# A change to a kernel

A Trainium2 kernel in raw Bass. Each change is traced through the code before it is run; then its result is given, and at the end why.

## The inputs

From the reference program:

~~~python
D_MODEL = 1024
BATCH = 1
SEQ = 512
DEPTH = 1
N_META = 16
BLOCK = 128
N_PAD = BLOCK - N_META
HG_HEADS = 4
HG_DK = 128
HG_DV = 128
HG_WIDTH = HG_HEADS * HG_DK
AT_QHEADS = 8
AT_KVHEADS = 2
AT_GROUP = AT_QHEADS // AT_KVHEADS
AT_HDIM = 64
AT_WIDTH = AT_QHEADS * AT_HDIM
AT_KV_WIDTH = AT_KVHEADS * AT_HDIM
WINDOW = 128
IN_COLS = 4 * HG_WIDTH + AT_WIDTH + 2 * AT_KV_WIDTH + 2 * D_MODEL
PK_HEADS = 8
N_KEYS = 128
N_EXPERTS = N_KEYS * N_KEYS
D_QUERY = 256
D_HALF = D_QUERY // 2
TOPK = 16
TOK_BLOCK = 256
EPS = 1e-6
kernel_name = "hybrid_hgrn2_swa_sink_peer_block"
_drawn_inputs = setup_inputs
def setup_inputs(seed: int = 0) -> dict:
    key = jax.random.key(seed)
    ks = jax.random.split(key, 17)
    f32 = jnp.float32
    nrm = lambda k, shape, s: jax.random.normal(k, shape, f32) * s
    return {
        "x": nrm(ks[0], (BATCH, SEQ, D_MODEL), 1.0),
        "meta_tokens": nrm(ks[1], (N_META, D_MODEL), 1.0),
        "mix_norm_g": 1.0 + nrm(ks[2], (DEPTH, D_MODEL), 0.02),
        "w_in": nrm(ks[3], (DEPTH, D_MODEL, IN_COLS), D_MODEL ** -0.5),
        "b_gate": nrm(ks[4], (DEPTH, 2 * D_MODEL), 0.02),
        "hg_lb_logits": nrm(ks[5], (DEPTH + 1, HG_WIDTH), 0.1),
        "hg_norm_g": 1.0 + nrm(ks[6], (DEPTH, HG_HEADS * HG_DV), 0.02),
        "attn_sinks": nrm(ks[7], (DEPTH, AT_QHEADS), 0.5),
        "w_branch_hg": nrm(ks[8], (DEPTH, HG_HEADS * HG_DV, D_MODEL), (HG_HEADS * HG_DV) ** -0.5),
        "w_branch_attn": nrm(ks[9], (DEPTH, AT_WIDTH, D_MODEL), AT_WIDTH ** -0.5),
        "w_out": nrm(ks[10], (DEPTH, D_MODEL, D_MODEL), D_MODEL ** -0.5),
        "ffn_norm_g": 1.0 + nrm(ks[11], (DEPTH, D_MODEL), 0.02),
        "peer_w_q": nrm(ks[12], (DEPTH, D_MODEL, PK_HEADS * D_QUERY), D_MODEL ** -0.5),
        "peer_subkeys": nrm(ks[13], (DEPTH, PK_HEADS, 2, N_KEYS, D_HALF), D_HALF ** -0.5),
        "peer_u": nrm(ks[14], (DEPTH, N_EXPERTS, D_MODEL), D_MODEL ** -0.5),
        "peer_v": nrm(ks[15], (DEPTH, N_EXPERTS, D_MODEL), 0.5),
        "final_norm_g": 1.0 + nrm(ks[16], (D_MODEL,), 0.02),
    }
def setup_inputs(seed=0):
    import zlib
    import numpy as np
    out = dict(_drawn_inputs(seed))
    spreads = {}
    factors = {'b_gate': 4.14, 'hg_norm_g': 2.715, 'attn_sinks': 61.629, 'final_norm_g': 8.19}
    for name, (base, spread) in spreads.items():
        noise = np.random.default_rng([zlib.crc32(name.encode()), seed]).standard_normal(out[name].shape)
        drawn = base * np.exp(spread * noise) if base else spread * noise
        out[name] = __import__('jax').numpy.asarray(drawn.astype(out[name].dtype))
    for name, factor in factors.items():
        out[name] = (out[name] * factor).astype(out[name].dtype)
    return out
~~~

## The kernel

This version passes the check below. Parts that the changes do not touch are left out, as marked.

~~~python
from contextlib import ExitStack
import concourse.bass as bass
from concourse import mybir
F32 = mybir.dt.float32
F32R = mybir.dt.float32r
U32 = mybir.dt.uint32
ALU = mybir.AluOpType
ACT = mybir.ActivationFunctionType
AX_X = mybir.AxisListType.X
P = 128
D = 1024
DC = D // P
TOK = 512
TT = TOK // P
META = 16
LEN = META + TOK
EPS = 1e-6
HH = 4
CH = 32
HALF = CH // 2
NCH = TOK // CH
# ... lines 22 to 33 left out
STARTS = [sum(PAIRS[:a]) for a in range(TOP)]
# ... lines 35 to 47 left out
DENSE = TOK - P
# ... lines 49 to 64 left out
SLOTS = 4
ITEMS_FIRST = SLOTS
DOTS = 32
FIN_AT = NK - 6
GATES_TURN = 24
GATES_HG = 24
# ... lines 71 to 77 stand in the diff
EARLY = 2 * P
SPLIT = (("hi", "hi"), ("hi", "lo"), ("lo", "hi"))
def need(eng, semaphore, value):
    if not (isinstance(value, int) and value <= 0):
        eng.wait_ge(semaphore, value)
def gates_before(n):
    return GATES_TURN + TT * GATES_HG + GATES_MID + min(GATES_AT, GATES_AT * 2 * n // (2 * HEADS + 1))
# ... lines 85 to 96 left out
    def done(self, ins):
        self.eng.wait_ge(self.sem, self.mark(ins))
    def until(self, count):
        self.eng.wait_ge(self.sem, count)
def build(nc, xT, x, params, sinks, ffn_g, final_g, wstream, uT, u, v, gates_dram, out):
    ctx = ExitStack()
    with ctx:
        BASE = 16512
        def at(name, shape, dt, offset):
            return nc.alloc_sbuf_tensor_at(name, shape, dt, offset=BASE + offset)
        def sem(name):
            return ctx.enter_context(nc.semaphore(name))
        C, A, B, Z, G0, RING, E, X = 0, 8192, 41984, 58880, 105344, 138112, 162688, 179584
        ident = at("ident", [P, P], F32, C)
        ones = at("ones", [P, P], F32, C + 512)
        iota = at("iota", [P, P], F32, C + 1024)
        bandmask = at("bandmask", [P, KEYS], F32, C + 1536)
        chunkmask = at("chunkmask", [P, CH], F32, C + 2624)
        par = at("par", [P, 36], F32, C + 2752)
        sink = at("sink", [P, AQ], F32, C + 2944)
        eps = at("eps", [P, 1], F32, C + 2976)
        lbw = at("lbw", [P, 6, HH], F32, C + 3008)
        rowstat = at("rowstat", [P, 3, TT], F32, C + 3104)
        atstat = at("atstat", [P, 3, 2], F32, C + 3168)
        ecol = at("ecol", [P, HH, NCH], F32, C + 3200)
        sd = at("sd", [P, TOK], F32, C + 3456)
        rstd = at("rstd", [P, TOK], F32, C + 5504)
        meta_sd = at("meta_sd", [META, 2], F32, C + 7552)
        mix_g, hg_g = par[:, 0:8], par[:, 8:12]
# ... lines 126 to 128 left out
        xt = at("xt", [P, DC, LEN], F32, B)
        xsq = at("xsq", [P, DC, LEN], F32, G0)
        zm = at("zm", [P, Z_META, LEN], F32, Z)
        zr = at("zr", [P, Z_REST, TOK], F32, Z + Z_META * LEN * 4)
        f_z, v_z, ak_z, av_z = zm[:, 0:4], zm[:, 4:8], zm[:, 8], zm[:, 9]
        q_z, og_z, aq_z = zr[:, 0:4], zr[:, 4:8], zr[:, 8:12]
        gates = at("gates", [P, N_GATE, TOK], F32, G0)
        raw = at("raw", [P, 2, D], F32, RING)
        w = {k: at("w" + k, [P, 2, D], F32R, RING + 8192 + i * 8192) for i, k in enumerate(("hi", "lo"))}
        decay = at("decay", [P, HH, LEN], F32, B)
        inv = at("inv", [P, HH, LEN], F32, B + 8448)
        starts = at("starts", [P, HH, LEN], F32, B + 8448)
        kk = at("kk", [P, HH, LEN], F32, E)
        qi = at("qi", [P, HH, TOK], F32, E + 8448)
        knat = at("knat", [P, TT, 512], F32, Z)
        vnat = at("vnat", [P, TT, 512], F32, X + 12288)
        znat = at("znat", [META, Z_META, P], F32, X + 20480)
        vmeta = znat[:, 4:8, :].rearrange("p h d -> p (h d)")
        avmeta = znat[:, 9, :]
        kmeta = at("kmeta", [META, 512], F32, X + 25600)
        avnat = at("avnat", [P, TT, P], F32, X + 27648)
        atsc = at("atsc", [P, 2, KEYS + 8], F32, X)
        atp = at("atp", [P, 2, KEYS + 8], F32, X + 2240)
# ... lines 152 to 161 stand in the diff
        mtmp = at("mtmp", [P, 2, 2, TOK], F32, B)
        held = {c: {k: at(f"held{c}{k}", [P, D], F32R, o + i * 4096) for i, k in enumerate(("hi", "lo"))}
                for c, o in zip(HELD, (B, B + 8192, E + 36864))}
        acc = at("acc", [P, TT, D], F32, Z + Z_META * LEN * 4 + 8192)
        ynat = at("ynat", [P, TT, D], F32, E)
        ffn_row = at("ffn_row", [P, D], F32, E + 32768)
        ysq = at("ysq", [P, 2, D], F32, A)
        hT = {k: at("hT" + k, [P, DC, TOK], F32R, G0 + i * 16384) for i, k in enumerate(("hi", "lo"))}
        keys = {k: at("keys" + k, [P, RS, NK], F32R, E + 16384 + i * 8192) for i, k in enumerate(("hi", "lo"))}
        q2 = {k: at("q2" + k, [P, 2, TOK], F32R, A + i * 4096) for i, k in enumerate(("hi", "lo"))}
# ... lines 172 to 191 left out
        gidx = at("gidx", [P, P], U32, C + 3456)
        dots = at("dots", [P, P], F32, C + 3968)
        pick_w = at("pick_w", [P, P], F32, C + 4480)
        col_g = at("col_g", [P, DENSE], F32, C + 4992)
# ... lines 196 to 210 left out
        fin_g = at("fin_g", [P, D], F32, G0 + 16384)
        fin_sq = at("fin_sq", [P, D], F32, G0 + 20480)
        def stored_act(n):
            s = n % LAG
            return act0[:, s] if s < 18 else act1[:, s - 18] if s < 36 else act2[s - 36][:]
# ... lines 216 to 223 stand in the diff
            u_hi u_lo v_hi v_lo u_mm gelu_ok prod_ok aw_hi aw_ok v_mm o2_mm o2_out item_ok dots_gelu dots_ok
            fss_ok fsd_ok fin_ok stored"""
        S = {n: sem(n) for n in names.split()}
        w_in, g_store, u_in, v_in, gm_in = ([sem(f"{n}{k}") for k in range(2)] for n in ("w_in", "g_store", "u_in", "v_in", "gm_in"))
        row_in = [sem(f"row_in{s}") for s in range(SLOTS)]
# ... lines 229 to 235 left out
        def key_step(c, a):
            return step_f[:].rearrange("p t (h c) a -> p t h c a", c=2)[:, :, :, c, a:a + 1].to_broadcast([P, TT, RH, TOP])
        @block.sync
        def _(sp):
# ... lines 240 to 247 left out
            sp.dma_start(sink[:], sinks.to_broadcast([P, AQ])).then_inc(S["sink_in"], 16)
# ... lines 249 to 265 left out
            def next_v(m):
                need(sp, S["v_lo"], m - 1)
                sp.dma_start(vraw[:, m % 2, :], v[m * P:(m + 1) * P]).then_inc(v_in[m % 2], 16)
            def next_gates(g):
                need(sp, S["prod_ok"], (g - 1) * GRP)
# ... lines 271 to 288 left out
            for m in range(NK):
# ... lines 290 to 295 left out
                if m == NPAIR + 2:
                    sp.wait_ge(S["u_mm"], NK)
                    sp.dma_start(fin_g[:], final_g.to_broadcast([P, D])).then_inc(S["fin_in"], 16)
# ... lines 299 to 302 left out
        @block.gpsimd
        def _(pool):
            chain = Chain(pool, poo)
            pool.memset(ones[:], 1.0)
            pool.memset(eps[:], EPS)
# ... lines 308 to 314 stand in the diff
            chain.done(pool.affine_select(out=bandmask[:, 0:P], in_=bandmask[:, 0:P], compare_op=ALU.is_gt,
                                          fill=HIDDEN, base=0, pattern=[[1, P]], channel_multiplier=-1))
            chain.done(pool.affine_select(out=bandmask[:, P:BAND], in_=bandmask[:, P:BAND], compare_op=ALU.is_ge,
                                          fill=HIDDEN, base=0, pattern=[[-1, P]], channel_multiplier=1))
            for r in range(P // CH):
                band = chunkmask[r * CH:(r + 1) * CH, :]
                chain.done(pool.affine_select(out=band, in_=band, compare_op=ALU.is_ge, fill=0.0,
                                              base=0, pattern=[[1, CH]], channel_multiplier=-1))
            pool.sem_inc(S["consts"], 1)
            def split_lo(n, k, dst):
                pool.wait_ge(S["w_hi"], n + 1)
                pool.tensor_tensor(dst["lo"], raw[:, k, :], dst["hi"].bitcast(F32), ALU.subtract).then_inc(S["w_lo"], 1)
# ... lines 327 to 330 left out
            def scale_blocks(first, last, dst, shift, copied, ok):
                with pool.Fori(first // 2, last // 2, 1) as it:
                    for k in range(2):
                        own = dst[:, bass.ds(it * 2 + (k - shift), 1)]
                        split_lo(it * 2 + (k + 2), k, slot(k))
                        pool.wait_ge(S[copied], it * 2 + (k + 1 - (T_GATE if dst is gates else 0)))
                        pool.tensor_tensor(own, own, rstd[:].unsqueeze(1), ALU.mult).then_inc(S[ok], 1)
            split_lo(2, 0, slot(0))
            pool.wait_ge(S["rstd_ok"], 1)
            for k in range(2):
# ... lines 341 to 343 left out
                own = zm[:, k:k + 1, META:LEN]
                pool.tensor_tensor(own, own, rstd[:].unsqueeze(1), ALU.mult).then_inc(S["z_out"], 1)
# ... lines 346 to 349 left out
            scale_blocks(T_GATE, T_BRANCH, gates, T_GATE, "gate_copied", "gate_out")
# ... lines 351 to 390 left out
        def transposed_src(n):
            dst = transposed_dst(n)
# ... lines 393 to 396 left out
        def _(act):
            def split_hi(n, k, dst=None):
# ... lines 399 to 403 left out
                act.activation(w["hi"][:, k, :] if dst is None else dst, raw[:, k, :], ACT.Copy).then_inc(S["w_hi"], 1)
# ... lines 405 to 407 left out
            act.activation(w["hi"][:, 0, 0:EARLY], raw[:, 0, 0:EARLY], ACT.Copy).then_inc(S["early_hi"], 1)
            act.wait_ge(S["par_in"], 16)
            for c in range(DC):
                act.wait_ge(xt_in[c], 16)
                act.activation(y["hi"][:, c, :], xt[:, c, :], ACT.Copy, scale=mix_g[:, c:c + 1]).then_inc(S["yhi_ok"], 1)
                if c == 0:
                    act.wait_ge(w_in[0], 16)
                    act.activation(w["hi"][:, 0, EARLY:D], raw[:, 0, EARLY:D], ACT.Copy).then_inc(S["w_hi"], 1)
                if c == 3:
                    split_hi(1, 1)
            for c in range(DC):
                act.activation(xsq[:, c, :], xt[:, c, :], ACT.Square).then_inc(S["xsq_ok"], 1)
            act.wait_ge(S["w_used"], 1)
            act.activation(zm[:, 0, META:LEN], ps[:, 0, :], ACT.Copy).then_inc(S["z_copied"], 1)
# ... lines 422 to 425 left out
            act.activation(sd[:], ps[:, 4, :], ACT.Sqrt, bias=eps[:], scale=1.0 / D).then_inc(S["sd_ok"], 1)
            def meta_out(it, k, own):
                act.activation(znat[:, own, :], ps[0:META, 2 + k:3 + k, 0:P],
                               ACT.Copy, scale=meta_sd[:, 1:2]).then_inc(S["zn_out"], 1)
            def z_pair(it, dst, shift, meta):
                for k in range(2):
                    own = bass.ds(it * 2 + (k - shift), 1)
                    act.wait_ge(S["w_used"], it * 2 + (k + 1))
                    if meta:
                        meta_out(it, k, own)
                    act.activation(dst[:, own, META:LEN] if meta else dst[:, own, :], ps[:, k:k + 1, :], ACT.Copy
                                   ).then_inc(S["z_copied"], 1)
                    split_hi(it * 2 + (k + 2), k)
            def z_tiles(first, last, dst, shift, meta):
                with act.Fori(first // 2, last // 2, 1) as it:
                    z_pair(it, dst, shift, meta)
            def gate_out(t):
                act.wait_ge(S["w_used"], T_GATE + t + 1)
                act.activation(gates[:, t, :], ps[:, 2 + t % 2, :], ACT.Copy).then_inc(S["gate_copied"], 1)
                split_hi(T_GATE + t + 2, t % 2)
            act.wait_ge(S["w_used"], 2)
            act.activation(zm[:, 1, META:LEN], ps[:, 1, :], ACT.Copy).then_inc(S["z_copied"], 1)
            split_hi(3, 1)
            act.wait_ge(S["meta_ok"], 1)
            for k in range(2):
                meta_out(0, k, slice(k, k + 1))
            act.wait_ge(S["lb_max"], 1)
            act.activation(lbw[:, 3:5], lbw[:, 1:3], ACT.Exp).then_inc(S["lb_exp"], 1)
            z_pair(1, zm, 0, True)
            act.wait_ge(S["mt_mm"], 1)
            act.activation(f_z[:, :, 0:META], ps[:, 4, 0:HH * META].rearrange("p (h t) -> p h t", h=HH),
                           ACT.Copy).then_inc(S["mt_out"], 1)
            act.wait_ge(S["mt_out"], 1)
            act.wait_ge(S["z_out"], 4)
            act.activation(f_z, f_z, ACT.Sigmoid).then_inc(S["f_sig"], 1)
            z_tiles(4, 8, zr, 4, False)
            z_tiles(8, 14, zm, 4, True)
            act.wait_ge(S["mt_mm"], 2)
            act.activation(ak_z[:, 0:META], ps[:, 5, 0:META], ACT.Copy).then_inc(S["mt_out"], 1)
            z_tiles(14, N_Z, zr, 10, False)
            for n in range(1, 10, 2):
                act.wait_ge(S["tr_mm"], n + 1)
                act.activation(transposed_dst(n), transposed_src(n), ACT.Copy).then_inc(S["tr_out_s"], 1)
            for t in gate_blocks_done(0, GATES_TURN):
# ... lines 470 to 489 stand in the diff
                need(act, S["atr_mm"], p)
                for s in range(2):
                    act.activation(atp[:, s, lo:KEYS + 1], atsc[:, s, lo:KEYS + 1], ACT.Exp, bias=atstat[:, 0, s:s + 1],
                                   accum_out=atstat[:, 1, s:s + 1]).then_inc(S["aexp"], 1)
            def turned(p):
                lo = P if p < 4 else 0
                act.wait_ge(S["atr_mm"], p + 1)
                need(act, S["apv_mm"], p)
                act.activation(atpT[:, :, lo:BAND], ps[:, 4:6, lo:BAND], ACT.Copy).then_inc(S["atr_out"], 1)
                act.activation(atpTm[:], ps[0:META, 4:6, BAND:BAND + P], ACT.Copy).then_inc(S["atr_out"], 1)
            def attention_hi(tt):
                act.wait_ge(S["apv_mm"], 4 * (tt + 1))
                act.activation(oat["hi"][:, :, tt * P:(tt + 1) * P],
                               ps[:, tt % 2, :].rearrange("p (c t) -> p c t", c=4), ACT.Copy).then_inc(S["oat_hi"], 1)
            for i in range(HEADS + 1):
# ... lines 505 to 507 left out
                    turned(i - 1)
                if i < HEADS:
                    exponentials(i)
                if i == HEADS:
                    attention_hi(TT - 1)
                for t in gate_blocks_done(gates_before(i), gates_before(i + 1)):
# ... lines 514 to 520 stand in the diff
                    act.wait_ge(S["gate_out"], t + 1)
                    act.activation(gates[:, t, :], gates[:, t, :], ACT.Sigmoid, bias=b_gate[:, t:t + 1]
                                   ).then_inc(S["gate_sig"], 1)
            for c in range(2):
                gate_sigmoids(c)
            act.wait_ge(S["asc_mm"], HEADS)
            act.dma_start(ffn_row[:], ffn_g.to_broadcast([P, D])).then_inc(S["ffn_in"], 16)
            act.dma_start(acc[:], x.rearrange("(t p) d -> p t d", p=P)).then_inc(S["acc_in"], 16)
            for c in range(DC):
# ... lines 530 to 533 left out
                act.activation(m["hi"][:, c, :], mtmp[:, c % 2, 0, :], ACT.Copy).then_inc(S["m_hi"], 1)
            def split_keys(k):
                split_hi(T_KEYS + k, k, keys["hi"][:, k * RH:(k + 1) * RH, :].rearrange("p r n -> p (r n)"))
            def mean_square(tt):
                act.wait_ge(S["acc_ok"], 2 * tt + 2)
                act.activation(ysq[:, tt % 2, :], acc[:, tt, :], ACT.Square,
                               accum_out=rowstat[:, 0, tt:tt + 1]).then_inc(S["ss_ok"], 1)
                act.wait_ge(S["ss_ok"], tt + 1)
                act.activation(rowstat[:, 1, tt:tt + 1], rowstat[:, 0, tt:tt + 1], ACT.Sqrt, bias=eps[:],
                               scale=1.0 / D).then_inc(S["ysd_ok"], 1)
            def turned_hi(tt):
                for n in (2 * tt, 2 * tt + 1):
                    act.wait_ge(S["ht_mm"], n + 1)
                    act.activation(turned_hT("hi", n), ps[:, n, :].rearrange("p (c t) -> p c t", c=4), ACT.Copy
# ... lines 548 to 564 left out
            def u_split(n, k):
                act.wait_ge(u_in[k], (n - k) * 8 + 16)
                need(act, S["u_mm"], n - 1)
                act.activation(uw["hi"][:, k, :], uraw[:, k, :], ACT.Copy).then_inc(S["u_hi"], 1)
            for n in range(RS + 1):
# ... lines 570 to 572 left out
                if n < RS:
                    act.wait_ge(S["w_used"], T_KEYS + n + 1)
                    need(act, S["s_mm"], n - 1)
                    act.activation(q2["hi"][:, n % 2, :], ps[:, n % 2, :], ACT.Copy).then_inc(S["q_hi"], 1)
                    if T_WQ + n + 2 < N_TILES:
                        split_hi(T_WQ + n + 2, n % 2)
                if n >= 1:
                    act.wait_ge(S["s_mm"], n)
                    need(act, S["s_used"], n - 2)
                    act.activation(score[:, (n - 1) % 2], ps[:, 2 + (n - 1) % 2, :].rearrange("p (t n) -> p t n", t=TT),
                                   ACT.Copy).then_inc(S["s_out"], 1)
# ... lines 584 to 592 left out
            def squares(tt):
                act.activation(fin_sq[:], acc[:, tt, :], ACT.Square, accum_out=rowstat[:, 0, tt:tt + 1]).then_inc(S["fss_ok"], 1)
            def spread(tt):
                act.wait_ge(S["fss_ok"], tt + 1)
                act.activation(rowstat[:, 1, tt:tt + 1], rowstat[:, 0, tt:tt + 1], ACT.Sqrt, bias=eps[:],
                               scale=1.0 / D).then_inc(S["fsd_ok"], 1)
            def v_split(m):
                act.wait_ge(v_in[m % 2], m // 2 * 16 + 16)
                need(act, S["v_mm"], m - 1)
                act.activation(vw["hi"][:, m % 2, :], vraw[:, m % 2, :], ACT.Copy).then_inc(S["v_hi"], 1)
            def weight_hi(m):
                act.wait_ge(S["prod_ok"], m + 1)
                need(act, S["v_mm"], m - 1)
                act.activation(act_w["hi"][:, m % 2, :], prod[:, m % 2, :], ACT.Copy).then_inc(S["aw_hi"], 1)
            for n in range(U_TOP):
                if n == 2:
                    act.wait_ge(S["tops_ok"], RS)
                    act.activation(top_f[:], top_i[:], ACT.Copy).then_inc(S["topf_ok"], 1)
# ... lines 611 to 613 left out
                if n == SUMS_I:
                    act.wait_ge(S["isum_mm"], 1)
                    act.activation(ei[:], grid(ps[:, 6, :]), ACT.Copy).then_inc(S["ei_ok"], 1)
                if n == SUMS_J:
                    act.wait_ge(S["jsum_mm"], 1)
                    act.activation(ej[:], grid(ps[:, 7, :]), ACT.Copy).then_inc(S["ej_ok"], 1)
                if n == TURN_J:
                    act.wait_ge(S["gate_mm"], 1)
                    act.activation(col_g[:], ps[:, 4, 0:DENSE], ACT.Copy).then_inc(S["col_ok"], 1)
# ... lines 623 to 679 left out
        def _(dve):
# ... lines 681 to 697 left out
            ins.then_inc(S["lb_max"], 1)
# ... lines 699 to 703 left out
            dve.reciprocal(meta_sd[:, 1:2], meta_sd[:, 0:1]).then_inc(S["meta_ok"], 1)
            dve.wait_ge(S["sd_ok"], 2)
            dve.reciprocal(rstd[:], sd[:]).then_inc(S["rstd_ok"], 1)
            dve.wait_ge(S["lb_exp"], 1)
            chain.done(dve.tensor_tensor(lbw[:, 1], lbw[:, 3], lbw[:, 4], ALU.add))
            chain.done(dve.reciprocal(lbw[:, 2], lbw[:, 1]))
            chain.done(dve.tensor_tensor(lbw[:, 0], lbw[:, 3], lbw[:, 2], ALU.mult))
            chain.done(dve.tensor_scalar(lbw[:, 5], lbw[:, 0], -1.0, 1.0, ALU.mult, ALU.add))
            dve.wait_ge(S["f_sig"], 1)
            for h in range(HH):
                ins = dve.tensor_scalar(f_z[:, h, :], f_z[:, h, :], lbw[:, 5, h:h + 1], lbw[:, 0, h:h + 1],
                                        ALU.mult, ALU.add)
            chain.done(ins)
            chain.done(dve.tensor_scalar(kk[:], f_z, -1.0, 1.0, ALU.mult, ALU.add))
# ... lines 718 to 722 left out
            chain.done(dve.tensor_tensor_scan(flat(decay[:]), flat(f_z), flat(starts[:]), 0.0, ALU.mult, ALU.add))
            chain.done(dve.tensor_scalar(decay[:], decay[:], TINY, None, ALU.max))
            chain.done(dve.reciprocal(inv[:], decay[:]))
            chunks = lambda ap: ap.rearrange("p (c i) -> p c i", i=CH)
            at_mid = lambda ap: chunks(ap)[:, :, HALF - 1:HALF].to_broadcast([P, NCH, HALF])
            dve.wait_ge(S["z_out"], 8)
            chain.done(dve.tensor_tensor(q_z, q_z, decay[:, :, META:LEN], ALU.mult))
            for h in range(HH):
                part = chunks(q_z[:, h, :])[:, :, 0:HALF]
                ins = dve.tensor_tensor(part, part, at_mid(inv[:, h, META:LEN]), ALU.mult)
            chain.done(ins)
            chain.done(dve.tensor_tensor(kk[:], kk[:], inv[:], ALU.mult))
            for h in range(HH):
                part = chunks(kk[:, h, META:LEN])[:, :, 0:HALF]
                ins = dve.tensor_tensor(part, part, at_mid(decay[:, h, META:LEN]), ALU.mult)
            chain.done(ins)
            for h in range(HH):
                ends = decay[:, h, :].rearrange("p (b i) -> p b i", i=HALF)[:, :, HALF - 1]
                ins = dve.tensor_tensor(ecol[:, h, :], ends[:, 0:NBLK - 1:2], ends[:, 1:NBLK:2], ALU.mult)
            chain.done(ins)
            for h in range(HH):
                ins = dve.tensor_tensor(chunks(qi[:, h, :]), chunks(q_z[:, h, :]),
                                        ecol[:, h, :].unsqueeze(2).to_broadcast([P, NCH, CH]), ALU.mult)
            ins.then_inc(S["hg_ok"], 1)
            for n in range(0, 10, 2):
                dve.wait_ge(S["tr_mm"], n + 1)
# ... lines 749 to 765 stand in the diff
                    need(dve, S["o_mm"], c - 2)
                    for h in range(HH):
                        head = slice(h * P, (h + 1) * P)
                        ins = dve.scalar_tensor_tensor(out=state[:, (c + 1) % 4, head], in0=state[:, c % 4, head],
# ... lines 770 to 783 stand in the diff
                if p == 0:
                    dve.wait_ge(S["sink_in"], 16)
                need(dve, S["aexp"], 2 * p)
                dve.tensor_copy(atsc[:, :, KEYS:KEYS + 1], sink[:].rearrange("p (s c) -> p s c", s=2)[:, :, c:c + 1])
                chain.done(dve.scalar_tensor_tensor(out=atsc[:, :, lo:KEYS], in0=ps[:, 6:8, lo:KEYS], scalar=HD ** -0.5,
                                                    in1=bandmask[:, lo:KEYS].unsqueeze(1).to_broadcast([P, 2, KEYS - lo]),
                                                    op0=ALU.mult, op1=ALU.add))
                dve.tensor_reduce(atstat[:, 0, :], atsc[:, :, lo:KEYS + 1], AX_X, ALU.max,
                                  negate=True).then_inc(S["amax"], 1)
            def normalise(p):
                lo = P if p < 4 else 0
                dve.wait_ge(S["aexp"], 2 * (p + 1))
                chain.done(dve.reciprocal(atstat[:, 2, :], atstat[:, 1, :]))
                for s in range(2):
                    ins = dve.tensor_scalar(atp[:, s, lo:KEYS], atp[:, s, lo:KEYS], atstat[:, 2, s:s + 1], None, ALU.mult)
                ins.then_inc(S["anorm"], 1)
            def attention_lo(tt):
                own = slice(tt * P, (tt + 1) * P)
                dve.wait_ge(S["oat_hi"], tt + 1)
                dve.tensor_tensor(oat["lo"][:, :, own], ps[:, tt % 2, :].rearrange("p (c t) -> p c t", c=4),
                                  oat["hi"][:, :, own].bitcast(F32), ALU.subtract).then_inc(S["oat_ok"], 1)
# ... lines 805 to 818 stand in the diff
                    dve.tensor_tensor(ohg["lo"][:, h, :], o_hg[:, h, :], ohg["hi"][:, h, :].bitcast(F32),
                                      ALU.subtract).then_inc(S["ohg_ok"], 1)
            attention_lo(TT - 1)
            dve.wait_ge(S["ohg_ok"], HH)
            for c in range(DC):
                s = c % 2
                dve.wait_ge(S["w_used"], T_BRANCH + c + 1)
                need(dve, S["m_ok"], c - 1)
                dve.wait_ge(S["gate_sig"], 2 * (c + 1))
                dve.tensor_tensor(mtmp[:, s, 0, :], gates[:, c, :], ps[:, 2 * s, :], ALU.mult)
                chain.done(dve.tensor_tensor(mtmp[:, s, 1, :], gates[:, DC + c, :], ps[:, 2 * s + 1, :], ALU.mult))
# ... lines 830 to 840 left out
            for tt in range(TT):
                for n in (2 * tt, 2 * tt + 1):
# ... lines 843 to 846 left out
                    own = acc[:, n // 2, n % 2 * 512:(n % 2 + 1) * 512]
                    dve.tensor_tensor(own, own, ps[:, n, :], ALU.add).then_inc(S["acc_ok"], 1)
                dve.wait_ge(S["ysd_ok"], tt + 1)
                chain.done(dve.reciprocal(rowstat[:, 2, tt:tt + 1], rowstat[:, 1, tt:tt + 1]))
                dve.scalar_tensor_tensor(out=ynat[:, tt, :], in0=acc[:, tt, :], scalar=rowstat[:, 2, tt:tt + 1],
                                         in1=ffn_row[:], op0=ALU.mult, op1=ALU.mult).then_inc(S["ynat_ok"], 1)
# ... lines 853 to 882 left out
            while a < TOP:
                same = PAIRS.count(PAIRS[a])
                wide = PAIRS[a]
                dst = cand[:, :, STARTS[a]:STARTS[a] + same * wide].rearrange("p n (a b) -> p n a b", b=wide)
# ... lines 887 to 907 left out
            dve.tensor_tensor(gs, bests, bests[:, :, 0:1].to_broadcast([P, TT * RH, TOP]), ALU.subtract).then_inc(S["soft"], 1)
# ... lines 909 to 926 left out
            dve.tensor_tensor(gs, gs, tot[:, 1, :].unsqueeze(2).to_broadcast([P, TT * RH, TOP]),
                              ALU.mult).then_inc(S["gate_ok"], 1)
# ... lines 929 to 937 left out
            dve.scalar_tensor_tensor(out=gidx[:], in0=flat_tile(ei), scalar=float(NK), in1=flat_tile(ej),
                                     op0=ALU.mult, op1=ALU.add).then_inc(S["gidx_ok"], 1)
# ... lines 940 to 947 left out
            def weigh(m):
# ... lines 949 to 953 left out
                dve.tensor_tensor(prod[:, m % 2, :].rearrange("p (c t) -> p c t", c=NPIECE),
                                  stored_act(m).rearrange("p (c t) -> p c t", c=NPIECE),
                                  gmat[:, g % 2, :, m % GRP, :], ALU.mult).then_inc(S["prod_ok"], 1)
# ... lines 957 to 960 left out
            def item(q):
                row, k = rows[q % SLOTS], q % P
                dve.wait_ge(row_in[q % SLOTS], q // SLOTS * 16 + 16)
                if q < P:
                    dve.scalar_tensor_tensor(out=row[:], in0=row[:], scalar=1.0, in1=ynat[:, 0, :], op0=ALU.mult,
                                             op1=ALU.mult, accum_out=dots[:, k:k + 1]).then_inc(S["item_ok"], 1)
                else:
# ... lines 968 to 971 left out
                    dve.scalar_tensor_tensor(out=acc[:, 0, :], in0=row[:], scalar=pick_w[:, k:k + 1], in1=acc[:, 0, :],
                                             op0=ALU.mult, op1=ALU.add).then_inc(S["item_ok"], 1)
            def scaled(tt):
# ... lines 975 to 978 left out
                dve.scalar_tensor_tensor(out=fin_o[:, tt, :], in0=acc[:, tt, :], scalar=rowstat[:, 2, tt:tt + 1],
                                         in1=fin_g[:], op0=ALU.mult, op1=ALU.mult).then_inc(S["fin_ok"], 1)
# ... lines 981 to 986 left out
            for batch in range(NBATCH):
# ... lines 988 to 995 left out
                dve.tensor_tensor(hot_g[:, s], hot_g[:, s], spread(2, DENSE + first % P), ALU.mult).then_inc(S["hot_ok"], 1)
# ... lines 997 to 1015 left out
            for vb in range(NK):
# ... lines 1017 to 1029 left out
                if vb - 2 in summed:
                    c = summed.index(vb - 2)
                    own = slice(c * DOTS, (c + 1) * DOTS)
# ... lines 1033 to 1037 left out
            for tt in range(1, TT):
                for j in (2 * tt - 2, 2 * tt - 1):
                    own = acc[:, tt, j % 2 * 512:(j % 2 + 1) * 512]
                    dve.wait_ge(S["o2_mm"], j + 1)
                    dve.tensor_tensor(own, own, ps[:, 2 + j, :], ALU.add).then_inc(S["o2_out"], 1)
# ... lines 1043 to 1046 left out
        def _(pe):
# ... lines 1048 to 1053 left out
            def project(k, rhs, dst):
                for c in range(DC):
                    own = parts(rhs, c, slice(META, LEN)) if rhs is y else parts(rhs, c)
# ... lines 1057 to 1088 left out
            def turn_meta(blocks, bank):
                for q, n in enumerate(blocks):
                    ins = pe.transpose(ps[:, bank, q * META:(q + 1) * META], znat[:, n, :], ident[0:META, 0:META])
                ins.then_inc(S["mt_mm"], 1)
# ... lines 1093 to 1104 left out
            def gate_products(first, last):
                for i in range(first, last):
                    t, c, (a, b) = i // (3 * DC), i // 3 % DC, SPLIT[i % 3]
                    if i % (3 * DC) == 0:
                        pe.wait_ge(S["w_lo"], T_GATE + t + 1)
                        need(pe, S["gate_copied"], t - 1)
                    ins = pe.matmul(ps[:, 2 + t % 2, :], w[a][:, t % 2, c * P:(c + 1) * P], y[b][:, c, META:LEN],
                                    start=i % (3 * DC) == 0, stop=(i + 1) % (3 * DC) == 0)
                    if (i + 1) % (3 * DC) == 0:
                        ins.then_inc(S["w_used"], 1)
            pe.wait_ge(S["z_out"], 14)
            for n in range(TURNED):
                need(pe, S["tr_out_s" if n % 2 else "tr_out_v"], n // 2)
                if n == 5:
                    pe.wait_ge(S["hg_ok"], 1)
                tile = lambda tt: slice(META + tt * P, META + (tt + 1) * P)
# ... lines 1121 to 1124 left out
                else:
                    srcs = [kk[:, h, tile(n - 5) if n < 9 else slice(0, META)] for h in range(HH)]
                rows = P if n < 9 else META
                for q, src in enumerate(srcs):
                    ins = pe.transpose(ps[0:rows, 6 + n % 2, q * P:(q + 1) * P], src, ident[:])
                ins.then_inc(S["tr_mm"], 1)
                gate_products(n * GATES_TURN // TURNED, (n + 1) * GATES_TURN // TURNED)
            for k in ("tr_out_v", "tr_out_s"):
                pe.wait_ge(S[k], 5)
            def chunk(c):
                return slice(c * CH, (c + 1) * CH)
            def rows(c):
                return slice(c * CH % P, c * CH % P + CH)
            def update(tt):
                pe.wait_ge(S["state_ok"], tt * PER + 1)
                for h in range(HH):
                    head = slice(h * P, (h + 1) * P)
                    for r in range(PER if tt < TT - 1 else PER - 1):
                        own = slice(r * CH, (r + 1) * CH)
# ... lines 1144 to 1165 stand in the diff
            ins.then_inc(S["upd_mm"], 1)
            within_scores(0)
            for tt in range(TT):
                gates_at = GATES_TURN + tt * GATES_HG
# ... lines 1170 to 1181 stand in the diff
                outputs(tt * PER + 3)
            def scores(p):
                tt, c = p // 4, p % 4
                need(pe, S["amax"], p)
                lo = P if tt == 0 else 0
                halves = [slice(s * HD, (s + 1) * HD) for s in range(2)]
# ... lines 1188 to 1191 left out
                    ins = pe.matmul(ps[:, 6 + s, BAND:KEYS], aq_z[kv, c, tt * P:(tt + 1) * P], ak_z[kv, 0:META],
                                    start=True, stop=True)
                ins.then_inc(S["asc_mm"], 1)
            pe.wait_ge(S["state_ok"], NCH)
            pe.wait_ge(S["mt_out"], 2)
# ... lines 1197 to 1208 stand in the diff
                for s in range(2):
                    for q in range(0 if p >= 4 else 1, 2):
                        pe.transpose(ps[:, 4 + s, q * P:(q + 1) * P], atp[:, s, q * P:(q + 1) * P], ident[:])
                    ins = pe.transpose(ps[0:META, 4 + s, BAND:BAND + P], atp[:, s, BAND:KEYS], ident[:])
                ins.then_inc(S["atr_mm"], 1)
            def values(p):
                tt, c = p // 4, p % 4
# ... lines 1216 to 1221 stand in the diff
                        pe.matmul(ps[kv, tt % 2, c * P:(c + 1) * P], avnat[:, tt - 1, kv], atpT[:, s, 0:P],
                                  start=True, stop=False)
                for s, kv in heads:
                    pe.matmul(ps[kv, tt % 2, c * P:(c + 1) * P], avnat[:, tt, kv], atpT[:, s, P:BAND],
                              start=tt == 0, stop=False)
# ... lines 1227 to 1229 left out
                ins.then_inc(S["apv_mm"], 1)
            for i in range(HEADS + 1):
# ... lines 1232 to 1235 left out
                gate_products(gates_before(i), gates_before(i + 1))
                if i:
                    values(i - 1)
            pe.wait_ge(S["ohg_ok"], HH)
            pe.wait_ge(S["oat_ok"], TT - 1)
            for c in range(DC):
                pe.wait_ge(S["w_lo"], T_BRANCH + c + 1)
                need(pe, S["br_f"], c - 1)
# ... lines 1244 to 1246 left out
                for side, src in enumerate((ohg, oat)):
                    if c == 0 and side == 1:
                        pe.wait_ge(S["oat_ok"], TT)
                    for q in range(4):
                        ins = three(ps[:, 2 * s + side, :], parts(w, s, slice((side * 4 + q) * P, (side * 4 + q + 1) * P)),
# ... lines 1252 to 1255 left out
            def out_product(n, c, weights):
                return three(ps[:, n, :], parts(m, c, slice(n // 2 * P, (n // 2 + 1) * P)), weights, c == 0, c == DC - 1)
            for c in range(HELD[0]):
                pe.wait_ge(S["w_lo"], T_OUT + c + 1)
                pe.wait_ge(S["m_ok"], c + 1)
                for n in (4, 5, 6, 7, 0, 1, 2, 3) if c == 0 else range(2 * TT):
                    if c == n == 0:
                        pe.wait_ge(S["br_f"], DC)
                    ins = out_product(n, c, parts(w, c % 2, slice(n % 2 * 512, (n % 2 + 1) * 512)))
# ... lines 1265 to 1285 left out
            def early_queries(n, half):
                own = slice(half * 2 * P, (half + 1) * 2 * P)
# ... lines 1288 to 1447 left out
    ins = [nc.dram_tensor(k, t.shape, F32, kind="ExternalInput").ap() for k, t in arrays.items()]
# ... lines 1449 to 1453 left out
~~~

## The check

Each version is built for the chip and then run in the instruction-level simulator with its race detector on. The run must end, and the outputs must be finite and agree with the reference within bounds. A version can fail by a data race, a semaphore race, a deadlock, NaN or inf, wrong values, a read of memory that it has not written, or a refusal by the build. The simulator fills memory that was never written with NaN and refuses most reads of bytes that still belong to an earlier tile. The race detector takes semaphore waits and drains, with what follows from them, as order. Queue order serves between TensorE's matmuls and transposes, except in the row-tile case below; on another engine it does not order a compute instruction's write after an earlier compute instruction's read, whatever the distance. It also counts as data races, when nothing orders them, two engines on one PSUM bank and 32-partition quadrant, reads included; two matmuls from different row tiles of one tiling mode into one bank and quadrant; and two Pool instructions in which different Q7 cores both read or both write the same 16 partitions, the cores being counted from each operand's start partition. A wait on an engine's compute instruction covers its earlier compute instructions. Most reads of SBUF or PSUM bytes last written under another tensor's name are refused, padding included.

## Change 1, to the kernel above

~~~diff
--- before.py
+++ after.py
@@ -71,7 +71,7 @@
 GATES_MID = 8
 GATES_AT = 256
 HEADS = TT * AQ // 2
-HD_AT = 8
+HD_AT = 2
 TURNED = 10
 PER = P // CH
 assert GATES_TURN + TT * GATES_HG + GATES_MID + GATES_AT == N_GATE * 3 * DC
@@ -152,10 +152,12 @@
         atpT = at("atpT", [P, 2, BAND], F32, X + 4480)
         atpTm = at("atpTm", [META, 2, P], F32, X + 6528)
         state = at("state", [P, 4, 512], F32, X)
-        within = at("within", [P, 2, HH, P], F32, X + 8192)
-        osq = at("osq", [P, HH, TOK], F32, Z)
+        within = at("within", [P, 2, HH, CH], F32, X + 8192)
+        o_nat = at("o_nat", [P, 512], F32, X + 9216)
+        o_sq = at("o_sq", [P, P], F32, X + 11264)
+        o_stat = at("o_stat", [P, 3, NCH], F32, C + 7568)
         o_hg = at("o_hg", [P, HH, TOK], F32, B)
-        orstd = at("orstd", [P, HH, TOK], F32, B + 8192)
+        osig = at("osig", [P, HH, TOK], F32, B + 8192)
         ohg = {k: at("ohg" + k, [P, HH, TOK], F32R, Z + i * 8192) for i, k in enumerate(("hi", "lo"))}
         oat = {k: at("oat" + k, [P, 4, TOK], F32R, E + i * 8192) for i, k in enumerate(("hi", "lo"))}
         m = {k: at("m" + k, [P, DC, TOK], F32R, A + i * 16384) for i, k in enumerate(("hi", "lo"))}
@@ -216,8 +218,8 @@
         ps = ctx.enter_context(nc.psum_tensor("ps", [P, 8, 512], F32))
         vec, poo = sem("vec"), sem("poo")
         names = """par_in sink_in acc_in fin_in consts early_in early_hi early_lo xsq_ok xadd_ok xsum_ok sd_ok meta_ok rstd_ok z_copied gate_copied zn_out yhi_ok y_ok w_hi w_lo w_used z_out
-            gate_out lb_exp lb_max f_sig og_sig og_used hg_ok tr_mm tr_out_v tr_out_s upd_mm state_ok wsc_mm within_ok
-            o_mm o_out osq_ok osum_mm osd_ok mt_mm mt_out gate_sig ohg_f ohg_hi ohg_ok asc_mm amax aexp anorm atr_mm atr_out apv_mm
+            gate_out lb_exp lb_max f_sig og_sig hg_ok tr_mm tr_out_v tr_out_s upd_mm state_ok wsc_mm within_ok
+            o_mm o_sum osd_ok on_ok ot_mm mt_mm mt_out gate_sig ohg_f ohg_hi ohg_ok asc_mm amax aexp anorm atr_mm atr_out apv_mm
             oat_hi oat_ok br_f m_hi m_ok acc_mm ffn_in acc_ok ss_ok ysd_ok ynat_ok ht_mm ht_hi ht_ok q_hi q_ok s_mm s_out
             s_used tops_ok topf_ok step_ok cand_ok soft soft_exp gate_ok pos_ok posb_mm isteps_ok jsteps_ok isum_mm jsum_mm ei_ok ej_ok gidx_ok
             ei_mm gate_mm ej_mm col_ok hot_ok g_mm g_out
@@ -308,7 +310,6 @@
             pool.iota(iota[:], [[1, P]], base=0, channel_multiplier=0, allow_small_or_imprecise_dtypes=True)
             pool.memset(ident[:], 0.0)
             pool.memset(bandmask[:], 0.0)
-            pool.memset(within[:], 0.0)
             chain.done(pool.memset(chunkmask[:], 1.0))
             chain.done(pool.affine_select(out=ident[:], in_=ident[:], compare_op=ALU.not_equal, fill=1.0,
                                           base=0, pattern=[[-1, P]], channel_multiplier=1))
@@ -470,20 +471,19 @@
                 gate_out(t)
             act.wait_ge(S["hg_ok"], 1)
             act.wait_ge(S["z_out"], N_Z)
-            act.activation(orstd[:], og_z, ACT.Sigmoid).then_inc(S["og_sig"], 1)
+            act.activation(osig[:], og_z, ACT.Sigmoid).then_inc(S["og_sig"], 1)
             for tt in range(TT):
                 act.wait_ge(S["o_mm"], (tt + 1) * P // CH)
-                act.activation(o_hg[:, :, tt * P:(tt + 1) * P], ps[:, tt % 2, :].rearrange("p (h t) -> p h t", h=HH),
-                               ACT.Copy).then_inc(S["o_out"], 1)
+                for r in range(PER):
+                    c = tt * PER + r
+                    act.activation(o_sq[:], ps[:, tt % 2, r * P:(r + 1) * P], ACT.Square,
+                                   accum_out=o_stat[:, 0, c:c + 1]).then_inc(S["o_sum"], 1)
+                own = slice(tt * PER, (tt + 1) * PER)
+                act.wait_ge(S["o_sum"], (tt + 1) * PER)
+                act.activation(o_stat[:, 1, own], o_stat[:, 0, own], ACT.Sqrt, bias=eps[:], scale=1.0 / P
+                               ).then_inc(S["osd_ok"], 1)
                 for t in gate_blocks_done(GATES_TURN + tt * GATES_HG, GATES_TURN + (tt + 1) * GATES_HG):
                     gate_out(t)
-            act.wait_ge(S["o_out"], TT)
-            act.activation(osq[:], o_hg[:], ACT.Square).then_inc(S["osq_ok"], 1)
-            act.wait_ge(S["og_used"], 1)
-            for h in range(HH):
-                act.wait_ge(S["osum_mm"], h + 1)
-                act.activation(orstd[:, h, :], ps[:, 4 + h % 2, :], ACT.Sqrt, bias=eps[:],
-                               scale=1.0 / P).then_inc(S["osd_ok"], 1)
             def exponentials(p):
                 lo = P if p < 4 else 0
                 act.wait_ge(S["amax"], p + 1)
@@ -514,7 +514,7 @@
                     gate_out(t)
                 if HD_AT <= i < HD_AT + 2 * HH and (i - HD_AT) % 2 == 0:
                     h = (i - HD_AT) // 2
-                    act.wait_ge(S["ohg_f"], (h + 1) * TT)
+                    act.wait_ge(S["ohg_f"], TT)
                     act.activation(ohg["hi"][:, h, :], o_hg[:, h, :], ACT.Copy).then_inc(S["ohg_hi"], 1)
             def gate_sigmoids(c):
                 for t in (c, DC + c):
@@ -749,17 +749,29 @@
                 dve.tensor_copy(transposed_dst(n), transposed_src(n)).then_inc(S["tr_out_v"], 1)
             dve.wait_ge(S["upd_mm"], 1)
             dve.tensor_copy(state[:, 0, :], ps[:, 4, :]).then_inc(S["state_ok"], 1)
+            def natural(tt):
+                own = slice(tt * PER, (tt + 1) * PER)
+                dve.wait_ge(S["osd_ok"], tt + 1)
+                chain.done(dve.reciprocal(o_stat[:, 2, own], o_stat[:, 1, own]))
+                dve.tensor_tensor(o_nat[:].rearrange("p (c e) -> p c e", c=PER),
+                                  ps[:, tt % 2, :].rearrange("p (c e) -> p c e", c=PER),
+                                  o_stat[:, 2, own].unsqueeze(2).to_broadcast([P, PER, P]), ALU.mult
+                                  ).then_inc(S["on_ok"], 1)
+            def gated(tt):
+                own = slice(tt * P, (tt + 1) * P)
+                by_chunk = lambda ap: ap.rearrange("p h (c t) -> p h c t", c=PER)
+                dve.wait_ge(S["ot_mm"], tt + 1)
+                dve.tensor_tensor(by_chunk(o_hg[:, :, own]), by_chunk(og_z[:, :, own]),
+                                  ps[:, tt % 2, :].rearrange("p (c h t) -> p h c t", c=PER, h=HH), ALU.mult
+                                  ).then_inc(S["ohg_f"], 1)
             for c in range(NCH):
                 if c * CH % P == 0:
                     tt = c * CH // P
                     dve.wait_ge(S["wsc_mm"], tt + 1)
                     need(dve, S["o_mm"], (tt - 1) * P // CH)
-                    for r in range(PER):
-                        own = slice(r * CH, (r + 1) * CH)
-                        ins = dve.tensor_tensor(within[own, tt % 2, :, own],
-                                                ps[own, tt % 2, 0:HH * CH].rearrange("p (h t) -> p h t", h=HH),
-                                                chunkmask[own].unsqueeze(1).to_broadcast([CH, HH, CH]), ALU.mult)
-                    ins.then_inc(S["within_ok"], 1)
+                    dve.tensor_tensor(within[:, tt % 2], ps[:, tt % 2, 0:HH * CH].rearrange("p (h t) -> p h t", h=HH),
+                                      chunkmask[:].unsqueeze(1).to_broadcast([P, HH, CH]), ALU.mult
+                                      ).then_inc(S["within_ok"], 1)
                 if c < NCH - 1:
                     dve.wait_ge(S["upd_mm"], c // PER + 2)
                     dve.wait_ge(S["state_ok"], c + 1)
@@ -770,14 +782,16 @@
                                                        scalar=ecol[:, h, c:c + 1], in1=ps[:, 4 + c % PER, head],
                                                        op0=ALU.mult, op1=ALU.add)
                     ins.then_inc(S["state_ok"], 1)
-            dve.wait_ge(S["og_sig"], 1)
-            for h in range(HH):
-                ins = dve.scalar_tensor_tensor(out=og_z[:, h, :], in0=og_z[:, h, :], scalar=hg_g[:, h:h + 1],
-                                               in1=orstd[:, h, :], op0=ALU.mult, op1=ALU.mult)
-            ins.then_inc(S["og_used"], 1)
-            dve.wait_ge(S["og_used"], 1)
-            dve.wait_ge(S["o_out"], TT)
-            chain.done(dve.tensor_tensor(og_z, og_z, o_hg[:], ALU.mult))
+                if c == PER - 1:
+                    dve.wait_ge(S["og_sig"], 1)
+                    for h in range(HH):
+                        ins = dve.scalar_tensor_tensor(out=og_z[:, h, :], in0=og_z[:, h, :], scalar=hg_g[:, h:h + 1],
+                                                       in1=osig[:, h, :], op0=ALU.mult, op1=ALU.mult)
+                    chain.done(ins)
+                if c >= PER and c % PER == 1:
+                    natural(c // PER - 1)
+                if c >= PER and c % PER == 2:
+                    gated(c // PER - 1)
             def logits(p):
                 lo, c = P if p < 4 else 0, p % 4
                 dve.wait_ge(S["asc_mm"], p + 1)
@@ -805,14 +819,12 @@
             dve.wait_ge(S["consts"], 1)
             for i in range(HEADS):
                 logits(i)
+                if i == 0:
+                    natural(TT - 1)
+                    gated(TT - 1)
                 if i >= 5 and i % 4 == 1:
                     attention_lo(i // 4 - 1)
                 normalise(i)
-                for k in range(4 * i // 3, min(4 * (i + 1) // 3, HH * TT)):
-                    h, own = k // TT, slice(k % TT * P, (k % TT + 1) * P)
-                    dve.wait_ge(S["osd_ok"], h + 1)
-                    chain.done(dve.reciprocal(orstd[:, h, own], orstd[:, h, own]))
-                    dve.tensor_tensor(o_hg[:, h, own], og_z[:, h, own], orstd[:, h, own], ALU.mult).then_inc(S["ohg_f"], 1)
                 if i >= HD_AT + 1 and (i - HD_AT) % 2 == 1 and i < HD_AT + 1 + 2 * HH:
                     h = (i - HD_AT) // 2
                     dve.wait_ge(S["ohg_hi"], h + 1)
@@ -1144,22 +1156,33 @@
                         ins = pe.matmul(ps[:, 4 + r, head], knat[own, tt, head], vnat[own, tt, head], start=True, stop=True)
                 ins.then_inc(S["upd_mm"], 1)
             def within_scores(tt):
-                need(pe, S["o_out"], tt - 1)
+                need(pe, S["ohg_f"], tt - 1)
                 for h in range(HH):
                     for cc in range(tt * PER, (tt + 1) * PER):
                         ins = pe.matmul(ps[rows(cc), tt % 2, h * CH:(h + 1) * CH],
                                         kk[:, h, META + cc * CH:META + (cc + 1) * CH], q_z[:, h, chunk(cc)],
                                         start=True, stop=True)
                 ins.then_inc(S["wsc_mm"], 1)
+            def place(r, h, tt):
+                return ps[h * CH:(h + 1) * CH, tt % 2, r * P:(r + 1) * P]
+            def within_products(tt):
+                for k in range(HH):
+                    for r in range(PER):
+                        h, own = (r + k) % HH, slice(r * CH, (r + 1) * CH)
+                        pe.matmul(place(r, h, tt), within[own, tt % 2, h, :], vnat[own, tt, h * P:(h + 1) * P],
+                                  start=True, stop=False)
             def outputs(c):
-                tt = c // PER
                 pe.wait_ge(S["state_ok"], c + 1)
                 for h in range(HH):
-                    head = slice(h * P, (h + 1) * P)
-                    dst = ps[:, tt % 2, h * P + c * CH % P:h * P + c * CH % P + CH]
-                    ins = pe.matmul(dst, state[:, c % 4, head], qi[:, h, chunk(c)], start=False,
-                                    stop=h == HH - 1 and (c + 1) * CH % P == 0)
+                    ins = pe.matmul(place(c % PER, h, c // PER), qi[:, h, chunk(c)], state[:, c % 4, h * P:(h + 1) * P],
+                                    start=False, stop=True)
                 ins.then_inc(S["o_mm"], 1)
+            def turn_outputs(tt):
+                pe.wait_ge(S["on_ok"], tt + 1)
+                for r in range(PER):
+                    own = slice(r * P, (r + 1) * P)
+                    ins = pe.transpose(ps[:, tt % 2, own], o_nat[:, own], ident[:])
+                ins.then_inc(S["ot_mm"], 1)
             for h in range(HH):
                 head = slice(h * P, (h + 1) * P)
                 ins = pe.matmul(ps[:, 4, head], kmeta[:, head], vmeta[:, head], start=True, stop=True)
@@ -1170,12 +1193,13 @@
                 update(tt)
                 gate_products(gates_at, gates_at + GATES_HG // 2)
                 pe.wait_ge(S["within_ok"], tt + 1)
-                for h in range(HH):
-                    pe.matmul(ps[:, tt % 2, h * P:(h + 1) * P], vnat[:, tt, h * P:(h + 1) * P],
-                              within[:, tt % 2, h, :], start=h == 0, stop=False)
+                within_products(tt)
                 outputs(tt * PER)
                 outputs(tt * PER + 1)
-                gate_products(gates_at + GATES_HG // 2, gates_at + GATES_HG)
+                gate_products(gates_at + GATES_HG // 2, gates_at + 3 * GATES_HG // 4)
+                if tt:
+                    turn_outputs(tt - 1)
+                gate_products(gates_at + 3 * GATES_HG // 4, gates_at + GATES_HG)
                 if tt + 1 < TT:
                     within_scores(tt + 1)
                 outputs(tt * PER + 2)
@@ -1197,12 +1221,7 @@
             pe.wait_ge(S["z_out"], N_Z)
             scores(0)
             gate_products(GATES_TURN + TT * GATES_HG, GATES_TURN + TT * GATES_HG + GATES_MID)
-            pe.wait_ge(S["osq_ok"], 1)
-            for h in range(HH):
-                need(pe, S["osd_ok"], h - 1)
-                pe.matmul(ps[:, 4 + h % 2, :], ones[:], osq[:, h, :], start=True, stop=True).then_inc(S["osum_mm"], 1)
-            pe.wait_ge(S["o_out"], TT)
-            pe.wait_ge(S["osd_ok"], HH)
+            turn_outputs(TT - 1)
             def turn(p):
                 pe.wait_ge(S["anorm"], p + 1)
                 need(pe, S["atr_out"], 2 * p)
@@ -1216,6 +1235,7 @@
                 pe.wait_ge(S["atr_out"], 2 * (p + 1))
                 if c == 0:
                     need(pe, S["oat_ok"], tt - 1)
+                    pe.wait_ge(S["ohg_f"], TT)
                 heads = [(s, slice(s * HD, (s + 1) * HD)) for s in range(2)]
                 if tt:
                     for s, kv in heads:
~~~

### Trace

1. Hunks in order.
- `HD_AT` goes from 8 to 2.
- `within` shrinks to [P,2,HH,CH]. `o_nat`, `o_sq`, `o_stat` and `osig` are new. `osq` and `orstd` go.
- Semaphores: `o_sum`, `on_ok`, `ot_mm` come in. `og_used`, `o_out`, `osq_ok`, `osum_mm` go.
- Pool: the `within` memset goes.
- ACT: per chunk Square with `accum_out`, then Sqrt, on banks 0/1. `ohg_hi` waits for `ohg_f` at TT.
- DVE: `natural`, `gated`, a full-tile mask multiply, and the gate scaling moved to c == 3.
- PE: `within_products` (bank tt%2, 32x32 tiles), `outputs` with swapped operands, `turn_outputs`, and the banks 4/5 column sums removed. `values` gains a wait on `ohg_f`.

2. Space. `within` takes 2*4*32*4 = 1024 bytes, X+8192 to X+9216. `o_nat` takes 2048, to X+11264, and `o_sq` takes 512, to X+11776, below `vnat` at X+12288. `o_stat` takes 3*16*4 = 192, C+7568 to C+7760, above `meta_sd` (ends C+7560) and below A at 8192. `osig` is B+8192 to B+16384, over `inv`/`starts` and the tail of `decay`. ACT writes it after `act.wait_ge(S["hg_ok"], 1)`, which comes after the last `decay` and `inv` reads. This closes.

3. Is `within` fully written without the memset? `dve.tensor_tensor(within[:, tt % 2], ps[:, tt % 2, 0:HH * CH]...)` writes all 128 partitions x 128 elements. `within_scores` fills rows(cc) for four cc, so all 128 partitions of those columns are written. Within a row quadrant r the layout is [s, h, t], and the triangular mask is `chunkmask`, built per 32 rows. This closes.

4. ACT and DVE semaphores. For tt=0: `o_mm` >= 4, four Squares take `o_sum` to 4, and Sqrt waits for 4 and sets `osd_ok`=1. At c=5 DVE `natural(0)` waits `osd_ok` >= 1 and sets `on_ok`=1. PE in trip tt=1 runs `outputs(4)`, `outputs(5)`, then `turn_outputs(0)` waits `on_ok` >= 1. `outputs(5)` needs `state_ok` 6, given by DVE at c=4, so there is no cycle. At c=6 `gated(0)` waits `ot_mm` >= 1 and gives `ohg_f`=1. `within_scores(2)` needs `ohg_f` >= 1 and comes after `turn_outputs(0)`. DVE at c=6 first needs `o_mm` >= 4 for its state write, already met. For the last tile: `scores(0)` precedes `turn_outputs(3)`, DVE runs `logits(0)`, then `natural(3)` and `gated(3)`, giving `ohg_f`=4. `turn(0)` waits `anorm`, which comes later on DVE, so PE is not blocked ahead of it. No deadlock shows.

5. Reuse of `o_nat` and bank tt%2. `natural(tt+1)` follows `gated(tt)` on DVE, and `gated` has waited for `ot_mm`, so PE has finished reading `o_nat`. The transposes overwrite bank tt%2 after `on_ok`, which comes after DVE's read and, through `osd_ok`, after ACT's Squares. `values(0)` writes bank 0 only after `pe.wait_ge(S["ohg_f"], TT)`. ACT and DVE do not read one bank at once, since DVE waits `osd_ok`. The layout also agrees: partition h*32+t and column r*128+e turn into partition e and column (r,h,t), which `gated` reads as `(c h t)`. This closes.

6. `HD_AT`=2. ACT splits heads at i=2,4,6,8 and DVE subtracts at i=3,5,7,9. ACT at i=2 needs `ohg_f`=4, which DVE gives after `logits(0)`. `ohg` hi and lo fill Z to Z+16384, while `ak_z` begins at Z+8*2112 = Z+16896. The `knat` reads by `update` came earlier on PE and are covered by `upd_mm` and what follows it. This closes.

7. `within_products`. The operands are `within[own, tt % 2, h, :]` and `vnat[own, tt, ...]` with own = partitions 32r to 32r+32, so K=32 and row tile r. The output is `ps[h * CH:(h + 1) * CH, tt % 2, r * P:(r + 1) * P]`, so M=32, column tile h, quadrant h of bank tt%2. All sixteen are in the 32x32 mode. By hand for tt=0:
- k=0: (r0,h0), (r1,h1), (r2,h2), (r3,h3).
- k=1: (r0,h1), (r1,h2), (r2,h3), (r3,h0).
- k=3: (r0,h3), (r1,h0), (r2,h1), (r3,h2).

8. Does the diagonal order keep row tiles apart? Inside one k all quadrants differ. But (r1,h1) of k=0 and (r0,h1) of k=1 both write bank 0, partitions 32 to 63, from row tiles 1 and 0. They are three instructions apart with no wait, increment or drain between them. The Trainium skill (PSUM page) says different row tiles may not access one PSUM bank at the same time, and that software must keep them apart. Its measurement is a collision for two such writes into one bank x quadrant at four or more fp32 columns. Here there are 128 columns, and the check lets queue order serve TensorE except across row tiles. The disjoint columns do not help, because the conflict is by bank and quadrant. Nothing closes this. It is met in the first `within_products(0)`, on every schedule.

9. Contrast with `update`: it also uses row tile r, but writes `ps[:, 4 + r, head]`, one bank per row tile, so it meets no such conflict. `outputs` contracts over 128 partitions (K=128, M=32), so it has no partial row tile. `within_scores` likewise has K=128.

10. `start=True` on each of the sixteen. The Trainium skill (PSUM page) says `first_mm` clears the bits of the whole 2 KiB bank on each quadrant the output touches. In quadrant 0 the order is r0, r3, r2, r1, so each start clears the bits of the columns before it. Only columns 128 to 256 (r=1) keep their bits. `outputs(0)` then writes r=0 with `start=False`, finds the bits clear and overwrites the within-chunk product. Three of every four (chunk, head) pieces therefore lose their intra-chunk term. The numbers stay finite and feed the norm, so they would be wrong by a large amount.

11. Weighing. Both faults are certain. The row-tile conflict on bank 0, quadrant 1, between (r1,h1) and (r0,h1), is met while the kernel runs; the cleared written-bits would mean wrong values. The forecast is a data race in `within_products`, with wrong values behind it.

Verdict before the run: it fails with a data race (chance of passing: 3 in 100).

### Result

The version was refused by the build.

~~~text
AssertionError: SBUF tensor o_stat_92 offset=24080 not aligned to 32
  line 1471, in kernel: build(nc, *ins, gates_dram, out)
  line 158, in build: o_stat = at("o_stat", [P, 3, NCH], F32, C + 7568)
  line 106, in at: return nc.alloc_sbuf_tensor_at(name, shape, dt, offset=BASE + offset)
~~~

## Trying a fix

The build refuses `o_stat_92` at offset 24080: `BASE` 16512 plus the new `C + 7568`, 16 past a multiple of 32, and the allocator asks for 32. Step 2 compared byte ranges only. `meta_sd` starts at 24064 and ends, padded, at 24096, so `C + 7584` is the next start; the other new offsets are multiples of 32. Steps 8 and 10 name two further certain faults behind the refusal. In `within_products`, (r1,h1) and (r0,h1) write one bank and quadrant from different row tiles, and sixteen starts clear written-bits still needed. A repair that keeps these diagonals must supply a completion wait or an explicit drain between them and one start per quadrant. The first diagonal touches each quadrant once, so it takes the only starts. A counter `wp_mm` keeps the small `within`, where zero-padded operands would need its old 4096 bytes.

~~~diff
--- before.py
+++ after.py
@@ -156,5 +156,5 @@
         o_nat = at("o_nat", [P, 512], F32, X + 9216)
         o_sq = at("o_sq", [P, P], F32, X + 11264)
-        o_stat = at("o_stat", [P, 3, NCH], F32, C + 7568)
+        o_stat = at("o_stat", [P, 3, NCH], F32, C + 7584)
         o_hg = at("o_hg", [P, HH, TOK], F32, B)
         osig = at("osig", [P, HH, TOK], F32, B + 8192)
@@ -220,5 +220,5 @@
         names = """par_in sink_in acc_in fin_in consts early_in early_hi early_lo xsq_ok xadd_ok xsum_ok sd_ok meta_ok rstd_ok z_copied gate_copied zn_out yhi_ok y_ok w_hi w_lo w_used z_out
             gate_out lb_exp lb_max f_sig og_sig hg_ok tr_mm tr_out_v tr_out_s upd_mm state_ok wsc_mm within_ok
-            o_mm o_sum osd_ok on_ok ot_mm mt_mm mt_out gate_sig ohg_f ohg_hi ohg_ok asc_mm amax aexp anorm atr_mm atr_out apv_mm
+            wp_mm o_mm o_sum osd_ok on_ok ot_mm mt_mm mt_out gate_sig ohg_f ohg_hi ohg_ok asc_mm amax aexp anorm atr_mm atr_out apv_mm
             oat_hi oat_ok br_f m_hi m_ok acc_mm ffn_in acc_ok ss_ok ysd_ok ynat_ok ht_mm ht_hi ht_ok q_hi q_ok s_mm s_out
             s_used tops_ok topf_ok step_ok cand_ok soft soft_exp gate_ok pos_ok posb_mm isteps_ok jsteps_ok isum_mm jsum_mm ei_ok ej_ok gidx_ok
@@ -1170,11 +1170,13 @@
                     for r in range(PER):
                         h, own = (r + k) % HH, slice(r * CH, (r + 1) * CH)
-                        pe.matmul(place(r, h, tt), within[own, tt % 2, h, :], vnat[own, tt, h * P:(h + 1) * P],
-                                  start=True, stop=False)
+                        ins = pe.matmul(place(r, h, tt), within[own, tt % 2, h, :], vnat[own, tt, h * P:(h + 1) * P],
+                                        start=k == 0, stop=False)
+                    ins.then_inc(S["wp_mm"], 1)
+                    pe.wait_ge(S["wp_mm"], tt * HH + k + 1)
             def outputs(c):
                 pe.wait_ge(S["state_ok"], c + 1)
                 for h in range(HH):
                     ins = pe.matmul(place(c % PER, h, c // PER), qi[:, h, chunk(c)], state[:, c % 4, h * P:(h + 1) * P],
-                                    start=False, stop=True)
+                                    start=False, stop=c % PER == PER - 1)
                 ins.then_inc(S["o_mm"], 1)
             def turn_outputs(tt):
~~~

`o_stat` starts at 24096 and ends at C+7776, below A. Each diagonal touches four separate quadrants and completes before the next, so no two row tiles meet in one. The only start per quadrant comes first; later pieces overwrite on clear bits and `outputs` adds. `wp_mm` counts 16, in queue order on PE, and the semaphore total equals the old kernel's. What remains is a left-out tensor near C+7584 or a fault hidden by the refusal; a pass is likelier than not. Chance of passing: 77 in 100.

The patched version failed with a data race.

~~~text
RaceCondition: Single-core race (core 0)
WRITE(o_sq_91) without proper synchronization with prior op WRITE(o_sq_91) which is Activation instruction #89, but this WRITE is only synchronized with Activation instructions through #85.
Prior Instruction I-2384 : ACT Activation wait:S[o_mm]>=4 out=[dt.float32@o_sq_91_set:[[128, 128], [1, 128]], dt.float32@o_stat_92_set:[[48, 128], [1, 1]]] in=[dt.float32@ps_set:[[4096, 128], [1, 128]], 0, 1, 0] func=ActivationFunctionType.Square  update:S[o_sum]++1
Current Instruction I-2385 : ACT Activation out=[dt.float32@o_sq_91_set:[[128, 128], [1, 128]], dt.float32@o_stat_92_set+1:[[48, 128], [1, 1]]] in=[dt.float32@ps_set+128:[[4096, 128], [1, 128]], 0, 1, 0] func=ActivationFunctionType.Square  update:S[o_sum]++1
~~~

### A second try, on top of the first

The first try's faults no longer show: the build takes `o_stat`, and the run reached the Squares. Another fault that the refusal hid now appears. The message sets two ACT Squares side by side, I-2384 into `o_stat` column 0 and I-2385 into column 1, the latter reading `ps_set+128`, so r=0 and r=1 of tile 0. Both write all of `o_sq`, and nothing is waited on between them, the later being synchronized only through #85 while the earlier is #89. The change brought one scratch tile of [P,P] for PER Squares with the wait on `o_sum` only after the loop. Each Square has to wait for the one before. Sixteen increments make c of them precede Square c, so `o_sum` >= c suffices. `o_nat` is also rewritten, but `gated` waits on `ot_mm` first, which PE raises after `on_ok`.

~~~diff
--- before.py
+++ after.py
@@ -477,4 +477,5 @@
                 for r in range(PER):
                     c = tt * PER + r
+                    need(act, S["o_sum"], c)
                     act.activation(o_sq[:], ps[:, tt % 2, r * P:(r + 1) * P], ACT.Square,
                                    accum_out=o_stat[:, 0, c:c + 1]).then_inc(S["o_sum"], 1)
~~~

Square c now starts only after c Squares have completed, which orders every rewrite of `o_sq`, across tiles too. ACT waits only for its own earlier increments, so no cycle can form; no byte or semaphore is added. `natural`, `gated` and the last tile's turn have not yet been seen to run, but their waits on `osd_ok`, `on_ok`, `ot_mm` and `ohg_f` trace closed, as does the layout. The remaining risk is a reuse of bytes in left-out lines. Chance of passing: 80 in 100.

The patched version passed the check.

The pass confirms offset, diagonals, starts and Squares together. No run showed the matmul faults that the first try calls certain, or tested alone the `start`, `stop` or diagonal hunks; the patched version was not run on a chip. The wait cures the reported race for the check. No line reads `o_sq`, and each Square sums into its own column of `o_stat`, so no output depended on the order of these writes to `o_sq`. At r=0 of each tile after the first it repeats the wait before the previous Sqrt. The change's layout stays.

## Why change 1 failed

An SBUF tensor's offset must be a multiple of 32, as the builder's assertion states. `BASE` is 516 × 32, so each printed offset has to be a multiple by itself, and those declared before the change were.

The second fault's rule is that queue order on ACT does not order two writes of the same bytes; a wait or a drain, or what follows from one, must. That nobody reads `o_sq` does not exempt it. Before the change, one Square wrote `osq` once.

On a chip. The build refuses this version, so no program exists and nothing reaches a chip.

The trace in hindsight. Step 2 went wrong. It closed on overlap alone, as if any free byte range were a legal place, and never divided the address by 32.

The printed code gave a hint. The older offsets in that area include 2624, 2752, 2944, 2976, 3008, 3104, 3168, 3200, 3456, 5504 and 7552, all multiples of 32. `eps` takes only 4 bytes, yet `lbw` follows it a full 32 bytes later.

Step 4 followed the count of `o_sum` to the Sqrt and on to DVE, but did not ask what orders one Square after another when all four write `o_sq`. Step 2 had placed that tile without listing its writers. This is the race that the first try's run brought out.

Steps 8 and 10 rest on the Trainium skill's PSUM rules, and their loop counts hold on a recount. The first try mended both before any run could show them. Step 11 ranked by what is met first while running, and so left out the build, which comes before any matmul.

To carry over. When a change adds tensors at hand-chosen SBUF offsets, compute base plus offset for each and check it against the 32-byte alignment that the builder asserts, besides checking for overlap. Do this before weighing any fault that needs a built program. Then list every writer of each new scratch tile: for the race detector, successive writes of the same SBUF bytes by one compute engine need a wait or a drain that orders them, even when nothing reads the tile.
